# A change to a kernel

A Trainium2 kernel in raw Bass. Each change is traced through the code before it is run; then its result is given, and at the end why.

## The inputs

From the reference program:

~~~python
D_MODEL = 1024
BATCH = 1
SEQ = 2048
DEPTH = 2
GRID_W = 64
CTX_LEN = 256
N_EVEN = (DEPTH + 1) // 2
N_ODD = DEPTH // 2
MLA_HEADS = 8
MLA_Q_LORA = 256
MLA_KV_LORA = 128
MLA_NOPE = 64
MLA_ROPE = 32
MLA_V = 64
MLA_WIDTH = MLA_HEADS * MLA_V
ML_HEADS = 4
ML_WIDTH = D_MODEL // 2
ML_HEAD_DIM = ML_WIDTH // ML_HEADS
ML_CONV = 3
ML_CHUNK = 128
AB_IN = MLA_Q_LORA + MLA_KV_LORA + MLA_ROPE + MLA_WIDTH + 2 * ML_WIDTH
AB_MIX = MLA_WIDTH + ML_WIDTH
NA_HEADS = 8
NA_HEAD_DIM = 64
NA_WIDTH = NA_HEADS * NA_HEAD_DIM
WIN_R = 8
WIN_C = 16
GQA_HEADS = 8
GQA_KV_HEADS = 2
GQA_HEAD_DIM = 64
GQA_WIDTH = GQA_HEADS * GQA_HEAD_DIM
GQA_KV_WIDTH = GQA_KV_HEADS * GQA_HEAD_DIM
CD_IN = 4 * NA_WIDTH + GQA_WIDTH + 2 * GQA_KV_WIDTH + GQA_WIDTH
CD_MIX = NA_WIDTH + GQA_WIDTH
Q_BLOCK = 128
ROPE_BASE = 10000.0
EPS = 1e-6
kernel_name = 'hybrid_mla_mlstm_natten_gqa_dit'
~~~

The reference program's inputs, by name, type and shape:

~~~text
x: float32 [1, 2048, 1024]
c: float32 [1, 1024]
ctx: float32 [1, 256, 1024]
c_ctx: float32 [1024]
w_mod: float32 [2, 1024, 3072]
b_mod: float32 [2, 3072]
g_norm: float32 [2, 1024]
ab_w_in: float32 [1, 1024, 1952]
ab_w_out: float32 [1, 1024, 1024]
mla_g_q: float32 [1, 256]
mla_w_uq: float32 [1, 256, 768]
mla_g_kv: float32 [1, 128]
mla_w_ukv: float32 [1, 128, 1024]
ml_conv_w: float32 [1, 3, 512]
ml_conv_b: float32 [1, 512]
ml_w_q: float32 [1, 4, 128, 128]
ml_w_k: float32 [1, 4, 128, 128]
ml_w_v: float32 [1, 4, 128, 128]
ml_w_gate: float32 [1, 2, 1536, 8]
ml_b_gate: float32 [1, 2, 8]
ml_g_head: float32 [1, 512]
ml_skip: float32 [1, 512]
cd_w_in: float32 [1, 1024, 3328]
cd_w_out: float32 [1, 1024, 1024]
na_rpb: float32 [1, 8, 15, 31]
gqa_g_q: float32 [1, 64]
gqa_g_k: float32 [1, 64]
g_final: float32 [1024]
~~~

## The kernel

This version passes the check below. Parts that the changes do not touch are left out, as marked.

~~~python
from contextlib import ExitStack
import numpy as np
import concourse.bass as bass
from concourse import mybir
F32 = mybir.dt.float32
BF16 = mybir.dt.bfloat16
F32R = mybir.dt.float32r
ALU = mybir.AluOpType
ACT = mybir.ActivationFunctionType
AX = mybir.AxisListType
P = 128
D = 1024
KD = D // P
SEQ = 2048
CTX = 256
T = SEQ + CTX
CH = 256
NLAT = SEQ // CH
# ... lines 19 to 21 left out
TILES = T // P
HEADS = 8
MLA_Q, MLA_KV, NOPE, ROPE, VD = 256, 128, 64, 32, 64
MLA_D = NOPE + ROPE
ML_HEADS, ML_D, ML_W = 4, 128, 512
AB_IN = MLA_Q + MLA_KV + ROPE + HEADS * VD + 2 * ML_W
NA_W, GQA_W, KV_HEADS = 512, 512, 2
KV_W = KV_HEADS * 64
CD_IN = 4 * NA_W + 2 * GQA_W + 2 * KV_W
# ... lines 31 to 33 left out
class Scope:
    def __init__(self, nc, stack, stage):
        self.nc, self.stack, self.stage, self.sems = nc, stack, stage, []
        stack.callback(self.clear)
    def sb(self, name, shape, dt=F32):
        return self.stack.enter_context(self.nc.sbuf_tensor(f"{self.stage}_{name}", shape, dt))
    def ps(self, name, shape, dt=F32):
        return self.stack.enter_context(self.nc.psum_tensor(f"{self.stage}_{name}", shape, dt))
    def sem(self, name):
        self.sems.append(self.nc.alloc_semaphore(name=f"{self.stage}_{name}"))
        return self.sems[-1]
    def clear(self):
        if self.sems:
            self.nc.clear_and_free_semaphores(self.sems)
            self.nc.all_engine_barrier()
def loop_address(eng, value):
    held = eng.snap(value)
    eng.to_reg(held * 4)
    return held
# ... lines 53 to 57 left out
def reduced(x):
    return x.bitcast(F32R)
def modulation(nc, d):
    with ExitStack() as stack:
# ... lines 62 to 67 left out
        acc = s.ps("acc", [2, 6, 512])
        cond_in, silu_done, bias_in = s.sem("cond_in"), s.sem("silu_done"), s.sem("bias_in")
        w_in = [s.sem(f"w_in{k}") for k in range(4)]
# ... lines 71 to 73 left out
        def _(sp):
# ... lines 75 to 81 left out
            with sp.Fori(0, 2) as l:
                used = [sp.snap(l * KD + k - 3 if k >= 4 else l * (k + 5)) for k in range(KD)]
                for k in range(KD):
                    sp.wait_ge(w_used, used[k])
                    sp.dma_start(w[:, k % 4, :],
                                 d["w_mod"][bass.ds(l, 1), k * P:(k + 1) * P, :].rearrange("a p n -> p (a n)")
                                 ).then_inc(w_in[k % 4], 16)
# ... lines 89 to 93 left out
        def _(pe):
            pe.wait_ge(silu_done, 1)
            with pe.Fori(0, 2) as l:
                for k in range(KD):
                    pe.wait_ge(w_in[k % 4], l * 32 + 16 * (k // 4 + 1))
                    if k == 0:
                        pe.wait_ge(acc_free, l)
                    for n in range(6):
                        mm = nc.tensor.matmul(acc[:, n, :], act[:, k, :], w[:, k % 4, n * 512:(n + 1) * 512],
                                              start=k == 0, stop=k == KD - 1)
                    mm.then_inc(w_used, 1)
        @block.vector
        def _(v):
            v.wait_ge(bias_in, 64)
            for l in range(2):
                v.wait_ge(w_used, KD * (l + 1))
                nc.vector.tensor_tensor(out=out[:, l, :], in0=acc[:].rearrange("c a n -> c (a n)"), in1=bias[:, l, :],
                                        op=ALU.add).then_inc(acc_free, 1)
        @block.gpsimd
        def _(g):
            for l in range(2):
# ... lines 115 to 128 stand in the diff
        half = s.sb("half", [P, 2])
        stage = {"v": s.sb("stage_v", [P, 2, 1024]), "a": s.sb("stage_a", [P, 2, 1024])}
        vec = s.sb("vec", [P, 2, 2, KD])
        gn = s.sb("gn", [P, KD])
        gain = s.sb("gain", [P, NCH, KD])
# ... lines 134 to 140 stand in the diff
        trans_done, trans_free = s.sem("trans_done"), s.sem("trans_free")
        acc_done = {k: s.sem(f"acc_done_{k}") for k in "va"}
        acc_free = {k: s.sem(f"acc_free_{k}") for k in "va"}
        stored = {k: [s.sem(f"stored_{k}{j}") for j in range(2)] for k in "va"}
        groups_of = {False: lat_groups, True: ctx_groups}
        per = {k: sum(g[3] for g in lat_groups if g[0] == k) for k in "va"}
        sets = {k: sum(g[0] == k for g in lat_groups) for k in "va"}
        def numbered(n):
            count, group, found = {"v": 0, "a": 0}, {"v": 0, "a": 0}, []
            for g in groups_of[isinstance(n, int) and n == NLAT]:
                found.append((group[g[0]], count[g[0]], g))
# ... lines 152 to 162 stand in the diff
            for c in range(2):
                for what in range(2):
# ... lines 165 to 198 stand in the diff
            pe.sem_inc(acc_free["a"], 2)
            pe.sem_inc(trans_free, 2)
            def transposes(n, u):
                pe.wait_ge(xn_done, n * 2 + 2)
                for q in range(4):
                    pe.wait_ge(trans_free, n * 4 + q + 1)
                    for kk in range(2):
# ... lines 206 to 212 stand in the diff
                    for i in range(count):
                        pe.wait_ge(acc_free[lane], n * per[lane] + first + i + 1)
# ... lines 215 to 230 stand in the diff
                else:
                    products(n, u, groups[:middle])
                    transposes(n + 1, 1 - u)
# ... lines 234 to 271 stand in the diff
            over_chunks(a, chunk)
        @block.vector
        def _(v):
# ... lines 275 to 296 stand in the diff
                nc.vector.tensor_scalar(vec[:, 1, c, :], vec[:, 1, c, :], 1.0, None, ALU.add).then_inc(gain_a, 1)
            v.wait_ge(gain_a, 2)
            for n in range(NCH):
                c = n // NLAT
                nc.vector.tensor_tensor(out=gain[:, n, :], in0=vec[:, 1, c, :], in1=gn[:], op=ALU.mult
# ... lines 302 to 327 stand in the diff
        wuq = s.sb("wuq", [P, 2, HEADS * MLA_D])
        wuk, wuv = s.sb("wuk", [P, HEADS * NOPE]), s.sb("wuv", [P, HEADS * VD])
        cos, sin = s.sb("cos", [MLA_D, T]), s.sb("sin", [MLA_D, T])
# ... lines 331 to 347 left out
        acc = s.ps("acc", [P, 2, 512])
# ... lines 349 to 356 left out
        stored = [s.sem(f"stored{u}") for u in range(2)]
        STORES = 5
        block = stack.enter_context(nc.Block())
        @block.sync
        def _(sp):
            def load(n, u):
                at = n * CH
                if not isinstance(n, int):
                    at = sp.snap(at)
                sp.dma_start(c[:, u, :, :], d["p0"][0:384, bass.ds(at, CH)].rearrange("(j p) t -> p j t", p=P)
                             ).then_inc(c_in[u], 16)
                sp.dma_start(kr[:, u, :], d["p0"][384:384 + ROPE, bass.ds(at, CH)]).then_inc(c_in[u], 16)
            def chunk(n, u):
                free, at = n * STORES * 8 + u * STORES * 8, n * CH
                values = [n * 8 + 8, n + 1, n * 14 + 16]
                if not isinstance(n, int):
                    free, at, values = sp.snap(free), loop_address(sp, at), [sp.snap(x) for x in values]
                    sp.wait_ge(stored[1 - u], free)
# ... lines 375 to 401 left out
            for to, name in ((cos, "mla_cos"), (sin, "mla_sin"), (turn, "mla_turn")):
                sp.dma_start(to[:], d[name]).then_inc(const_in, 16)
# ... lines 404 to 475 left out
        def _(v):
# ... lines 477 to 480 left out
            def scale(n, u):
# ... lines 482 to 484 left out
                for j in range(3):
                    nc.vector.scalar_tensor_tensor(out=cn[:, u, j, :], in0=c[:, u, j, :], scalar=g[:, j:j + 1],
                                                   in1=inv[:, u, (j // 2) * CH:(j // 2) * CH + CH], op0=ALU.mult,
                                                   op1=ALU.mult).then_inc(cn_done, 1)
            def chunk(n, u):
                for h in range(HEADS):
                    v.wait_ge(rot_done, n * 8 + h + 1)
                    nc.vector.tensor_tensor(out=qr[:, u, h, :], in0=rot[0:MLA_D, h % 2, 0:CH],
                                            in1=sin[:, bass.ds(n * CH, CH)], op=ALU.mult).then_inc(turned, 1)
                    nc.vector.tensor_tensor(out=qc[:, u, h, :], in0=qs[:, u, h, :], in1=cos[:, bass.ds(n * CH, CH)],
                                            op=ALU.mult).then_inc(kept, 1)
# ... lines 496 to 501 left out
                nc.vector.tensor_tensor(out=krot[:, u, :], in0=rotk[0:ROPE, 0:CH], in1=sink[:, bass.ds(n * CH, CH)],
                                        op=ALU.mult).then_inc(turnedk, 1)
                nc.vector.tensor_tensor(out=kc[:, u, :], in0=kr[:, u, :], in1=cosk[:, bass.ds(n * CH, CH)],
                                        op=ALU.mult).then_inc(keptk, 1)
# ... lines 506 to 526 left out
def attention(nc, d, name, dim, q_src, k_src, v_src, gate_src, mix, with_ctx):
    with ExitStack() as stack:
        s = Scope(nc, stack, name)
# ... lines 530 to 533 left out
        steps = [(c, j) for c, (_, _, keys) in enumerate(q_chunks) for j in keys]
        pieces = [(t, j * 512, min(512, T - j * 512)) for t in range(SEQ // P) for j in range(5)]
        if with_ctx:
            pieces += [(t, SEQ, CTX) for t in range(SEQ // P, TILES)]
        NS, NP, NQ, QT = len(steps), len(pieces), len(q_chunks), heads_q // P
        scale = float(dim) ** -0.5
        NEGS = 2 if with_ctx else 1
# ... lines 541 to 547 stand in the diff
            carried.setdefault(carriers[i * len(carriers) // NP], []).append(i)
        stacked = 2 * dim <= P
        SPLITS = 6
        SKIP = -NS % (RS // 2)
# ... lines 552 to 557 left out
        k_raw, q_raw, v_raw = s.sb("k_raw", [dim, T]), s.sb("q_raw", [dim + 1, heads_q]), s.sb("v_raw", [P, TILES, VD])
# ... lines 559 to 561 left out
        ident = s.sb("ident", [P, P])
        prob = s.sb("prob", [P, RP, 512])
        prob_high, prob_low = s.sb("prob_high", [P, RS, 512]), s.sb("prob_low", [P, RS, 512])
        part = s.sb("part", [P, 2, NP])
        neg = s.sb("neg", [P, 2, QT])
        row = s.sb("row", [QT, 2, P])
        gate = s.sb("gate", [VD, 2, 512])
        inv, share, out = s.sb("inv", [VD, 512]), s.sb("share", [VD, 512]), s.sb("out", [VD, 2, 512])
        first = s.ps("first", [P, 2, 512])
        score = s.ps("score", [P, 2, 512])
        acc = s.ps("acc", [P, 2, 512])
        turned = s.ps("turned", [QT, 512])
        made, ident_in = s.sem("made"), s.sem("ident_in")
        qkv_in = [s.sem(f"qkv_in{u}") for u in range(2)]
        gate_in = [s.sem(f"gate_in{u}") for u in range(2)]
        stored = [s.sem(f"stored{u}") for u in range(2)]
# ... lines 578 to 585 left out
        def over_heads(eng, body):
            body(0, 0, True, True)
            with eng.Fori(0, HEADS // 2 - 1) as i:
                body(i * 2 + 1, 1, False, True)
                body(i * 2 + 2, 0, False, True)
            body(HEADS - 1, 1, False, False)
# ... lines 592 to 598 stand in the diff
                    sp.wait_ge(kb_done, wait[1])
                sp.dma_start(k_raw[:], k_src[bass.ds(h, 1), :, :].rearrange("a r t -> (a r) t")
# ... lines 601 to 640 stand in the diff
            for b in range(2):
                sp.wait_ge(stored[b], 16 * HEADS * NQ // 2)
        @block.tensor
        def _(pe):
# ... lines 645 to 647 left out
            def find(h, u, i):
                t, col, wide = pieces[i]
                pe.wait_ge(first_free, h * NP + i + 1)
                nc.tensor.matmul(first[:, i % 2, 0:wide], qb[:, t * P:(t + 1) * P], kb[:, col:col + wide],
                                 start=True, stop=True).then_inc(first_done, 1)
            def turn(h, u):
                pe.wait_ge(neg_done, h * NEGS + NEGS)
                pe.wait_ge(row_done, h)
                nc.tensor.transpose(turned[:, 0:P], neg[:, u, :], ident[:]).then_inc(turn_done, 1)
            def scores(h, u, g):
                c, j = steps[g]
                col, wide, _ = q_chunks[c]
# ... lines 660 to 663 left out
                for i, (ks, qs, rows) in enumerate(products):
                    mm = nc.tensor.matmul(score[:, n % 2, 0:wide], reduced(ks[0:rows, u, j * P:(j + 1) * P]),
                                          reduced(qs[0:rows, u, col:col + wide]), start=i == 0, stop=i == len(products) - 1)
                mm.then_inc(score_done, 1)
            def values(h, u, g):
                c, j = steps[g]
                col, wide, keys = q_chunks[c]
# ... lines 671 to 674 left out
                to = acc[:, (u * NQ + c) % 2, 0:wide]
                nc.tensor.matmul(to, reduced(v_high[:, u, j, :]), reduced(prob_high[:, n, 0:wide]),
# ... lines 677 to 701 left out
            pe.wait_ge(ident_in, 16)
# ... lines 703 to 709 left out
        def _(a):
# ... lines 711 to 714 left out
            def again(h, u):
                a.wait_ge(split_done, h * SPLITS + 1)
                nc.scalar.copy(reduced(k_high[dim:2 * dim, u, :]), k_high[0:dim, u, :]).then_inc(again_done, 1)
                a.wait_ge(split_done, h * SPLITS + 4)
                nc.scalar.copy(reduced(q_rest[0:dim, u, :]), q_high[0:dim, u, :]).then_inc(again_done, 1)
            def part_high(h, u, g, is_first):
                wide = q_chunks[steps[g][0]][1]
# ... lines 722 to 725 left out
                nc.scalar.copy(reduced(prob_high[:, slot(u, g), 0:wide]), prob[:, n % RP, 0:wide]).then_inc(high_done, 1)
            def head(h, u, is_first, more):
                a.wait_ge(row_in[u], h * 8 - u * 8 + 16)
                nc.scalar.copy(reduced(q_max[dim:dim + 1, u, :]), q_raw[dim:dim + 1, :]).then_inc(row_set, 1)
# ... lines 730 to 853 left out
        gate = s.sb("gate", [P, 2, D])
        gf = s.sb("gf", [P, D])
        ssq, ms, rstd, half = (s.sb(n, [P, 2, 2]) for n in ("ssq", "ms", "rstd", "half"))
        acc = s.ps("acc", [P, 2, D])
        w_in, gate_in, half_done = s.sem("w_in"), s.sem("gate_in"), s.sem("half_done")
        m_in = [s.sem(f"m_in{u}") for u in range(2)]
        stored = [s.sem(f"stored{u}") for u in range(2)]
# ... lines 861 to 875 left out
            def load(at, u):
                sp.dma_start(m[:, u, :, :], mix[:, bass.ds(at, CH)].rearrange("(k p) t -> p k t", p=P)).then_inc(m_in[u], 16)
                sp.dma_start(x[:, u, :, :], x_src[bass.ds(at, CH), :].rearrange("(a p) n -> p a n", p=P)).then_inc(m_in[u], 16)
# ... lines 879 to 945 left out
def gqa_qkv(nc, d):
    with ExitStack() as stack:
        s = Scope(nc, stack, "gqa")
        NT = 5
# ... lines 950 to 960 left out
        stored = [s.sem(f"stored{u}") for u in range(2)]
# ... lines 962 to 964 left out
        STORES = 7
        LOADS = 3
# ... lines 967 to 969 left out
            def load(at, u):
                q_at = SEQ - CH if isinstance(at, int) and at == SEQ else at
                sp.dma_start(c[:, u, 0:4, :], d["gq"][:, bass.ds(q_at, CH)].rearrange("(j p) t -> p j t", p=P)
                             ).then_inc(c_in[u], 16)
                sp.dma_start(c[:, u, 4, :], d["gk"][:, bass.ds(at, CH)]).then_inc(c_in[u], 16)
                sp.dma_start(vt[:, u, :, :], d["gv"][bass.ds(at, CH), :].rearrange("(a p) n -> p a n", p=P)
                             ).then_inc(c_in[u], 16)
# ... lines 977 to 1067 left out
NA_TILES = WIN_R * GRID_W // P + 1
# ... lines 1069 to 1071 left out
BIAS_W = 128
MASKED = -1e30
def na_window(t):
    last = SEQ // P - NA_TILES
# ... lines 1076 to 1079 left out
def neighbourhood(nc, d):
    with ExitStack() as stack:
        s = Scope(nc, stack, "na")
        NU = SEQ // P
        q, k = s.sb("q", [64, 2, SEQ]), s.sb("k", [64, 2, T])
        v_ = s.sb("v", [P, 2, TILES, P])
        gate, out = s.sb("gate", [64, 2, SEQ]), s.sb("out", [64, 2, SEQ])
        ident, zeros = s.sb("ident", [P, P]), s.sb("zeros", [P, HEADS * 19 * BIAS_W // P])
# ... lines 1088 to 1096 left out
        trans = s.ps("trans", [P, 2, 512])
        acc = s.ps("acc", [P, 2, 512])
        made, zeros_out, table_out, const_in = s.sem("made"), s.sem("zeros_out"), s.sem("table_out"), s.sem("const_in")
        head_in = [s.sem(f"head_in{u}") for u in range(2)]
        stored = [s.sem(f"stored{u}") for u in range(2)]
# ... lines 1102 to 1106 left out
        LOADS = 6
# ... lines 1108 to 1120 left out
            def load(h, u):
                sp.dma_start(k[:, u, :], d["nak"][bass.ds(h * 64, 64), :]).then_inc(head_in[u], 16)
                sp.dma_start(q[:, u, :], d["naq"][bass.ds(h * 64, 64), 0:SEQ]).then_inc(head_in[u], 16)
                sp.dma_start(v_[:, u, :, 0:64], d["nav"][:, bass.ds(h * 64, 64)].rearrange("(j p) n -> p j n", p=P)
                             ).then_inc(head_in[u], 16)
                sp.dma_start(gate[:, u, :], d["gate_na"][bass.ds(h * 64, 64), 0:SEQ]).then_inc(head_in[u], 16)
                table = d["na_table"]
                for b in range(2):
                    source = bass.AP(tensor=table.tensor, offset=table.offset + h * (19 * BIAS_W) + (1 - b) * BIAS_W,
                                     ap=[[1, GRID_W], [BIAS_W, NA_DIFFS], [1, GRID_W]])
                    sp.dma_start(raw[b * GRID_W:(b + 1) * GRID_W, u, :, :], source).then_inc(head_in[u], 16)
# ... lines 1132 to 1286 left out
def mlstm_chunks(nc, d, s, gi, gf):
    H = ML_HEADS
    R = GATE_ROWS
# ... lines 1290 to 1299 left out
    acc = s.ps("acc", [P, 2, 512])
# ... lines 1301 to 1306 left out
    stored = [s.sem(f"stored{u}") for u in range(2)]
# ... lines 1308 to 1441 left out
def mlstm_scans(nc, d, s, gi, gf):
    R = GATE_ROWS
# ... lines 1444 to 1447 left out
    ident = s.sb("ident", [P, P])
    cols = s.sb("cols", [P, 2, TILES, R])
# ... lines 1450 to 1554 left out
def mlstm_recurrence(nc, d):
    with ExitStack() as stack:
        s = Scope(nc, stack, "mlr")
        H, R = ML_HEADS, GATE_ROWS
# ... lines 1559 to 1565 left out
        cols = s.sb("cols", [P, 2 * TILES * R])
# ... lines 1567 to 1572 left out
        stored = [[s.sem(f"stored{dr}{u}") for u in range(2)] for dr in range(2)]
# ... lines 1574 to 1606 left out
            def load(dr, u, tile, start):
                into = loaded[dr][u]
                sp.dma_start(rows[:, dr, u, :], d["ml_rows"][dr, bass.ds(tile, 1), :].rearrange("o n -> (o n)")
                             .partition_broadcast(P)).then_inc(into, 16)
                sp.dma_start(kt[:, dr, u, :], d["lk"][bass.ds(tile, 1)].rearrange("o p n -> (o p) n")).then_inc(into, 16)
                sp.dma_start(qt[:, dr, u, :], d["lq"][bass.ds(tile, 1)].rearrange("o p n -> (o p) n")).then_inc(into, 16)
                sp.dma_start(ktok[:, dr, u, :], d["ltok"][0, bass.ds(start, P), :]).then_inc(into, 16)
                sp.dma_start(vt[:, dr, u, :, 0:P], by_head(d["ltok"][1, bass.ds(start, P), :])).then_inc(into, 16)
            def store(at, done, u):
                for dr in range(2):
                    sp.wait_ge(h_made[dr], done)
                    sp.dma_start(d["hd"][dr, bass.ds(at, 1)].rearrange("o p n -> (o p) n"), hd[:, dr, u, :]
                                 ).then_inc(stored[dr][u], 16)
# ... lines 1620 to 1737 left out
def mlstm_output(nc, d):
    with ExitStack() as stack:
# ... lines 1740 to 1742 left out
        h, centred, square, root, rstd, normed, skipped = (s.sb(n, [P, 2, ML_W]) for n in (
            "h", "centred", "square", "root", "rstd", "normed", "skipped"))
# ... lines 1745 to 1750 left out
        stored = [s.sem(f"stored{u}") for u in range(2)]
# ... lines 1752 to 1772 left out
            def store(n, u):
                at, done = n * CH, n + 3
                if not isinstance(n, int):
                    at, done = loop_address(sp, at), sp.snap(done)
                sp.wait_ge(out_made, done)
                for a in range(2):
                    sp.dma_start(d["mix0"][512:, bass.ds(at, CH)][:, a * P:(a + 1) * P].rearrange("(h p) l -> p h l", p=P),
                                 out[:, u, a, :].rearrange("p (h l) -> p h l", h=H)).then_inc(stored[u], 16)
# ... lines 1781 to 1798 left out
        def _(v):
            def chunk(n, u):
# ... lines 1801 to 1806 left out
                nc.vector.tensor_tensor(out=centred[:], in0=h[:], in1=mu[:], op=ALU.subtract).then_inc(centred_made, 1)
                v.wait_ge(root_made, n + 1)
                nc.vector.reciprocal(rstd[:], root[:]).then_inc(rstd_made, 1)
                v.wait_ge(rstd_made, n + 1)
                v.wait_ge(added, n * H)
                nc.vector.tensor_tensor(out=normed[:], in0=centred[:], in1=rstd[:], op=ALU.mult).then_inc(normed_made, 1)
# ... lines 1813 to 1815 left out
                for k in range(H):
                    head = slice(k * P, (k + 1) * P)
                    nc.vector.scalar_tensor_tensor(out=out[:, u, :, head], in0=normed[:, :, head], scalar=gain[:, k:k + 1],
                                                   in1=skipped[:, :, head], op0=ALU.mult, op1=ALU.add).then_inc(added, 1)
# ... lines 1820 to 1827 left out
        def _(a):
            def chunk(n, u):
                a.wait_ge(loaded[u], n * 48 - u * 48 + 96)
                a.wait_ge(added, n * H)
                for k in range(H):
                    head = slice(k * P, (k + 1) * P)
                    ins = nc.scalar.activation(skipped[:, :, head], xc[:, u, :, head], ACT.Copy, scale=skip[:, k:k + 1])
                ins.then_inc(skip_made, 1)
# ... lines 1836 to 1845 left out
        def _(pe):
            def chunk(n, u):
                for x, total, ready, free, done in ((h, mu, h_made, centred_made, mu_done),
                                                    (square, var, square_made, root_made, var_done)):
                    pe.wait_ge(ready, n + 1)
                    pe.wait_ge(free, n)
                    for a in range(2):
                        mm = nc.tensor.matmul(total[:, a, :], mean[:], x[:, a, :], start=True, stop=True)
                    mm.then_inc(done, 1)
# ... lines 1855 to 1864 left out
def shape_constants():
    def rotary(rows, first, dim):
# ... lines 1867 to 1872 left out
        for base in range(first, rows, dim):
# ... lines 1874 to 1882 left out
    c = {"ident": np.eye(P, dtype=np.float32)}
# ... lines 1884 to 1887 left out
    for t in (0, 1, 2, SEQ // P - 2, SEQ // P - 1):
        first, var = na_window(t)
        assert first - t == NA_OFFSETS[var]
        for b in range(2):
            row = 2 * t + b
            top = min(max(row - WIN_R // 2, 0), ROWS - WIN_R)
            for j in range(NA_TILES):
                for a in range(2):
                    if top <= 2 * (first + j) + a < top + WIN_R:
                        for col in range(GRID_W):
                            left = min(max(col - WIN_C // 2, 0), GRID_W - WIN_C)
                            mask[var, b, col, j, a, left:left + WIN_C] = 0.0
# ... lines 1900 to 1904 left out
def build(nc, ins, out, scratch_kind="Internal", stages=(0, 99)):
    d = dict(ins)
    for name, shape in SCRATCH.items():
        if name not in d:
# ... lines 1909 to 1922 stand in the diff
        lambda: output(nc, d, 1, d["mix1"], d["cd_w_out"][0], d["x1"], out[0], False, True),
    ]
    for step in steps[stages[0]:stages[1]]:
        step()
def kernel(**inputs):
# ... lines 1928 to 1931 left out
    laid["x_all"] = np.concatenate([laid["x"][0], laid["ctx"][0]], axis=0)
# ... lines 1933 to 1935 left out
    arrays, ins = {}, {}
    for name, a in laid.items():
        arrays[f"in_{name}_dram"] = a = np.ascontiguousarray(a)
        ins[name] = nc.dram_tensor(f"in_{name}_dram", a.shape, mybir.dt.from_np(a.dtype), kind="ExternalInput").ap()
    out = nc.dram_tensor("out_0_dram", (1, SEQ, D), F32, kind="ExternalOutput").ap()
    build(nc, ins, out)
    r = run(nc, [arrays], core_ids=[0])
    return r.results[0]["out_0_dram"]
~~~

## The check

Each version is built for the chip and then run in the instruction-level simulator with its race detector on. The run must end, and the outputs must be finite and agree with the reference within bounds. A version can fail by a data race, a semaphore race, a deadlock, NaN or inf, wrong values, a read of memory that it has not written, or a refusal by the build. The simulator fills memory that was never written with NaN and refuses most reads of bytes that still belong to an earlier tile. The race detector takes semaphore waits and drains, with what follows from them, as order. Queue order serves between TensorE's matmuls and transposes, except in the row-tile case below; on another engine it does not order a compute instruction's write after an earlier compute instruction's read, whatever the distance. It also counts as data races, when nothing orders them, two engines on one PSUM bank and 32-partition quadrant, reads included; two matmuls from different row tiles of one tiling mode into one bank and quadrant; and two Pool instructions in which different Q7 cores both read or both write the same 16 partitions, the cores being counted from each operand's start partition. A wait on an engine's compute instruction covers its earlier compute instructions. Most reads of SBUF or PSUM bytes last written under another tensor's name are refused, padding included.

## Change 1, to the kernel above

~~~diff
--- before.py
+++ after.py
@@ -115,14 +115,15 @@
                 g.wait_ge(acc_free, l + 1)
                 g.dma_start(d["mod"][l], out[:, l, :]).then_inc(out_done, 16)
             g.wait_ge(out_done, 32)
-def projection(nc, d, layer, x_src, w_src, width, lat_groups, ctx_groups):
+def projection(nc, d, layer, name, x_src, w_src, w_col, width, lat_groups, ctx_groups):
     with ExitStack() as stack:
-        s = Scope(nc, stack, f"proj{layer}")
-        w = s.sb("w", [P, KD, width])
+        s = Scope(nc, stack, name)
+        w_high, w_low = s.sb("w_high", [P, KD, width]), s.sb("w_low", [P, KD, width])
+        w_raw = s.sb("w_raw", [P, 2, width // 2])
         ident = s.sb("ident", [P, P])
-        x = s.sb("x", [P, 2, 2, D])
-        ht = s.sb("ht", [P, 2, KD, CH])
-        junk = s.sb("junk", [P, 2, D])
+        x = s.sb("x", [P, 2, D])
+        h_high, h_low, h_raw = s.sb("h_high", [P, 2, KD, CH]), s.sb("h_low", [P, 2, KD, CH]), s.sb("h_raw", [P, KD, CH])
+        junk = s.sb("junk", [P, 2, D], BF16)
         ssq = s.sb("ssq", [P, 2, 2])
         ms = s.sb("ms", [P, 2, 2])
         rstd = s.sb("rstd", [P, 2, 2])
@@ -134,7 +135,10 @@
         shift = s.sb("shift", [P, NCH, KD])
         trans = s.ps("trans", [P, 2, 512])
         acc = {"v": s.ps("acc_v", [P, 2, 512]), "a": s.ps("acc_a", [P, 2, 512])}
-        w_in, ident_in, vec_in = s.sem("w_in"), s.sem("ident_in"), s.sem("vec_in")
+        w_high_made, w_split, h_high_made, h_split = (s.sem(n) for n in (
+            "w_high_made", "w_split", "h_high_made", "h_split"))
+        w_in = [s.sem(f"w_in{u}") for u in range(2)]
+        ident_in, vec_in = s.sem("ident_in"), s.sem("vec_in")
         x_in = [s.sem(f"x_in{u}") for u in range(2)]
         gain_a, gain_done, shift_done, half_done = s.sem("gain_a"), s.sem("gain_done"), s.sem("shift_done"), s.sem("half_done")
         ssq_done, ms_done, rstd_done, xn_done = s.sem("ssq_done"), s.sem("ms_done"), s.sem("rstd_done"), s.sem("xn_done")
@@ -152,11 +156,13 @@
                 count[g[0]] += g[3]
                 group[g[0]] += 1
             return found
+        def buffer(lane, u, q):
+            return (u * sets[lane] + q) % 2
         middle = len(lat_groups) // 2
         block = stack.enter_context(nc.Block())
         @block.sync
         def _(sp):
-            sp.dma_start(x[:, 0, :, :], x_src[0:CH, :].rearrange("(a p) n -> p a n", p=P)).then_inc(x_in[0], 16)
+            sp.dma_start(x[:], x_src[0:CH, :].rearrange("(a p) n -> p a n", p=P)).then_inc(x_in[0], 16)
             sp.dma_start(ident[:], d["ident"]).then_inc(ident_in, 16)
             sp.dma_start(gn[:], d["g_norm"][layer].rearrange("(k p) -> p k", p=P),
                          allow_slow_non_contiguous=True).then_inc(vec_in, 16)
@@ -165,34 +171,39 @@
                     sp.dma_start(vec[:, what, c, :],
                                  d["mod"][layer, c, what * D:(what + 1) * D].rearrange("(k p) -> p k", p=P),
                                  allow_slow_non_contiguous=True).then_inc(vec_in, 16)
-            for k in range(KD):
-                sp.dma_start(w[:, k, :], w_src[k * P:(k + 1) * P, :]).then_inc(w_in, 16)
+            for i in range(2 * KD):
+                if i > 1:
+                    sp.wait_ge(w_split, i - 1)
+                at = w_col + (i % 2) * (width // 2)
+                sp.dma_start(w_raw[:, i % 2, :], w_src[i // 2 * P:(i // 2 + 1) * P, at:at + width // 2]
+                             ).then_inc(w_in[i % 2], 16)
             def chunk(n, u):
                 last = isinstance(n, int)
                 groups = numbered(n)
                 freed = [n * per[g[0]] + first + g[3] + 2 for _, first, g in groups]
-                used, at = n * 4, n * CH
+                used, at = n * 4 + 4, n * CH
                 if not last:
                     freed, used, at = [sp.snap(f) for f in freed], sp.snap(used), loop_address(sp, at)
                     sp.wait_ge(trans_done, used)
-                    sp.dma_start(x[:, 1 - u, :, :],
+                    sp.dma_start(x[:],
                                  x_src[bass.ds(at + CH, CH), :].rearrange("(a p) n -> p a n", p=P)
                                  ).then_inc(x_in[1 - u], 16)
                 for (q, first, (lane, kind, col, count, cols, dst)), value in zip(groups, freed):
                     sp.wait_ge(acc_free[lane], value)
-                    st = stage[lane][:, q % 2, :]
+                    b = buffer(lane, u, q)
+                    st = stage[lane][:, b, :]
                     if kind == "f":
                         sp.dma_start(dst[:, bass.ds(at, CH)].rearrange("(j p) t -> p j t", p=P),
                                      st[:, 0:count * CH].rearrange("p (j t) -> p j t", t=CH)
-                                     ).then_inc(stored[lane][q % 2], 16)
+                                     ).then_inc(stored[lane][b], 16)
                     else:
                         sp.dma_start(dst[bass.ds(at, CH), :].rearrange("(a p) n -> p a n", p=P),
                                      st[:, 0:2 * cols].rearrange("p (a n) -> p a n", a=2)
-                                     ).then_inc(stored[lane][q % 2], 16)
+                                     ).then_inc(stored[lane][b], 16)
             over_chunks(sp, chunk)
             for k in "va":
                 for j in range(2):
-                    sp.wait_ge(stored[k][j], 8 * (NLAT * sets[k] + sum(g[0] == k for g in ctx_groups)))
+                    sp.wait_ge(stored[k][j], 16 * ((NLAT * sets[k] + sum(g[0] == k for g in ctx_groups) + 1 - j) // 2))
         @block.tensor
         def _(pe):
             pe.sem_inc(acc_free["v"], 2)
@@ -206,7 +217,7 @@
                         for a in range(2):
                             k = 2 * q + kk
                             mm = nc.tensor.transpose(trans[:, q % 2, kk * CH + a * P:kk * CH + (a + 1) * P],
-                                                     x[:, u, a, k * P:(k + 1) * P], ident[:])
+                                                     x[:, a, k * P:(k + 1) * P], ident[:])
                     mm.then_inc(trans_done, 1)
             def products(n, u, groups):
                 for q, first, (lane, kind, col, count, cols, dst) in groups:
@@ -215,16 +226,20 @@
                         bank = acc[lane][:, (first + i) % 2, :]
                         for a in ([0, 1] if kind == "tt" else [i]):
                             for k in range(KD):
-                                if kind == "f":
-                                    mm = nc.tensor.matmul(bank[:, 0:CH], w[:, k, col + i * P:col + (i + 1) * P],
-                                                          ht[:, u, k, :], start=k == 0, stop=k == KD - 1)
-                                else:
-                                    to = a * cols if kind == "tt" else 0
-                                    mm = nc.tensor.matmul(bank[:, to:to + cols], ht[:, u, k, a * P:(a + 1) * P],
-                                                          w[:, k, col:col + cols], start=k == 0, stop=k == KD - 1)
+                                for j, (w, h) in enumerate(((w_high, h_high), (w_high, h_low), (w_low, h_high))):
+                                    first_of, last_of = k == 0 and j == 0, k == KD - 1 and j == 2
+                                    if kind == "f":
+                                        mm = nc.tensor.matmul(
+                                            bank[:, 0:CH], w[:, k, col + i * P:col + (i + 1) * P].bitcast(F32R),
+                                            h[:, u, k, :].bitcast(F32R), start=first_of, stop=last_of)
+                                    else:
+                                        to = a * cols if kind == "tt" else 0
+                                        mm = nc.tensor.matmul(
+                                            bank[:, to:to + cols], h[:, u, k, a * P:(a + 1) * P].bitcast(F32R),
+                                            w[:, k, col:col + cols].bitcast(F32R), start=first_of, stop=last_of)
                         mm.then_inc(acc_done[lane], 1)
             def chunk(n, u):
-                pe.wait_ge(trans_free, n * 4 + 6)
+                pe.wait_ge(h_split, n + 1)
                 groups = numbered(n)
                 if isinstance(n, int):
                     products(n, u, groups)
@@ -234,38 +249,41 @@
                     products(n, u, groups[middle:])
             pe.wait_ge(ident_in, 16)
             transposes(0, 0)
-            pe.wait_ge(w_in, 16 * KD)
+            pe.wait_ge(w_split, 2 * KD)
             over_chunks(pe, chunk)
-        def leave(eng, lane, n, groups, move):
+        def leave(eng, lane, n, u, groups, move):
             for q, first, (of, kind, col, count, cols, dst) in groups:
                 if of != lane:
                     continue
-                eng.wait_ge(stored[lane][q % 2], n * (8 * sets[lane]) + 16 * (q // 2))
+                b = buffer(lane, u, q)
+                if not (isinstance(n, int) and n == 0 and q < 2):
+                    eng.wait_ge(stored[lane][b], n * (8 * sets[lane]) + 8 * (q - b))
                 wide = {"f": CH, "t": cols, "tt": 2 * cols}[kind]
                 for i in range(count):
                     eng.wait_ge(acc_done[lane], n * per[lane] + first + i + 1)
-                    move(stage[lane][:, q % 2, i * wide:(i + 1) * wide], acc[lane][:, (first + i) % 2, 0:wide]
+                    move(stage[lane][:, b, i * wide:(i + 1) * wide], acc[lane][:, (first + i) % 2, 0:wide]
                          ).then_inc(acc_free[lane], 1)
         @block.scalar
         def _(a):
             def silu(out, in_):
                 return nc.scalar.activation(out, in_, ACT.Silu)
             def modulate(n, u):
+                a.wait_ge(h_split, n)
                 for q in range(4):
                     a.wait_ge(trans_done, n * 4 + q + 1)
                     for kk in range(2):
                         k = 2 * q + kk
-                        ins = nc.scalar.activation(ht[:, u, k, :], trans[:, q % 2, kk * CH:(kk + 1) * CH], ACT.Identity,
+                        ins = nc.scalar.activation(h_raw[:, k, :], trans[:, q % 2, kk * CH:(kk + 1) * CH], ACT.Identity,
                                                    scale=gain[:, bass.ds(n, 1), k], bias=shift[:, bass.ds(n, 1), k])
                     ins.then_inc(trans_free, 1)
             def chunk(n, u):
                 groups = numbered(n)
                 if isinstance(n, int):
-                    leave(a, "a", n, groups, silu)
+                    leave(a, "a", n, u, groups, silu)
                 else:
-                    leave(a, "a", n, groups[:middle], silu)
+                    leave(a, "a", n, u, groups[:middle], silu)
                     modulate(n + 1, 1 - u)
-                    leave(a, "a", n, groups[middle:], silu)
+                    leave(a, "a", n, u, groups[middle:], silu)
             a.wait_ge(gain_done, NCH)
             a.wait_ge(shift_done, NCH)
             modulate(0, 0)
@@ -275,22 +293,27 @@
             def normalise(n, u):
                 v.wait_ge(x_in[u], (n - u) * 8 + 16)
                 for a in range(2):
-                    nc.vector.tensor_tensor_reduce(junk[:, a, :], x[:, u, a, :], x[:, u, a, :], 1.0, 0.0, ALU.mult,
+                    nc.vector.tensor_tensor_reduce(junk[:, a, :], x[:, a, :], x[:, a, :], 1.0, 0.0, ALU.mult,
                                                    ALU.add, ssq[:, u, a:a + 1]).then_inc(ssq_done, 1)
                 v.wait_ge(ssq_done, n * 2 + 2)
                 nc.vector.tensor_scalar(ms[:, u, :], ssq[:, u, :], 1.0 / D, EPS, ALU.mult, ALU.add).then_inc(ms_done, 1)
                 v.wait_ge(rstd_done, n + 1)
                 for a in range(2):
-                    nc.vector.tensor_scalar(x[:, u, a, :], x[:, u, a, :], rstd[:, u, a:a + 1], None, ALU.mult
+                    nc.vector.tensor_scalar(x[:, a, :], x[:, a, :], rstd[:, u, a:a + 1], None, ALU.mult
                                             ).then_inc(xn_done, 1)
             def chunk(n, u):
                 groups = numbered(n)
                 if isinstance(n, int):
-                    leave(v, "v", n, groups, nc.vector.tensor_copy)
+                    leave(v, "v", n, u, groups, nc.vector.tensor_copy)
                 else:
-                    leave(v, "v", n, groups[:1], nc.vector.tensor_copy)
+                    leave(v, "v", n, u, groups[:1], nc.vector.tensor_copy)
                     normalise(n + 1, 1 - u)
-                    leave(v, "v", n, groups[1:], nc.vector.tensor_copy)
+                    leave(v, "v", n, u, groups[1:-1], nc.vector.tensor_copy)
+                    high(n + 1, 1 - u)
+                    leave(v, "v", n, u, groups[-1:], nc.vector.tensor_copy)
+            def high(n, u):
+                v.wait_ge(trans_free, n * 4 + 6)
+                nc.vector.tensor_copy(reduced(h_high[:, u, :, :]), h_raw[:]).then_inc(h_high_made, 1)
             nc.vector.memset(half[:], -0.5).then_inc(half_done, 1)
             v.wait_ge(vec_in, 80)
             for c in range(2):
@@ -302,26 +325,38 @@
                                         ).then_inc(gain_done, 1)
                 nc.vector.tensor_copy(shift[:, n, :], vec[:, 0, c, :]).then_inc(shift_done, 1)
             normalise(0, 0)
+            high(0, 0)
+            for i in range(2 * KD):
+                half_no = slice(i % 2 * (width // 2), (i % 2 + 1) * (width // 2))
+                v.wait_ge(w_in[i % 2], 16 * (i // 2) + 16)
+                nc.vector.tensor_copy(reduced(w_high[:, i // 2, half_no]), w_raw[:, i % 2, :]).then_inc(w_high_made, 1)
+                v.wait_ge(w_high_made, i + 1)
+                nc.vector.tensor_tensor(out=reduced(w_low[:, i // 2, half_no]), in0=w_raw[:, i % 2, :],
+                                        in1=w_high[:, i // 2, half_no], op=ALU.subtract).then_inc(w_split, 1)
             over_chunks(v, chunk)
         @block.gpsimd
         def _(g):
             def root(n, u):
                 g.wait_ge(ms_done, n + 1)
                 nc.gpsimd.tensor_tensor(out=rstd[:, u, :], in0=ms[:, u, :], in1=half[:], op=ALU.pow).then_inc(rstd_done, 1)
+                g.wait_ge(h_high_made, n + 1)
+                nc.gpsimd.tensor_tensor(out=reduced(h_low[:, u, :, :]), in0=h_raw[:], in1=h_high[:, u, :, :],
+                                        op=ALU.subtract).then_inc(h_split, 1)
             g.wait_ge(half_done, 1)
             over_chunks(g, root)
 def proj0_groups(d):
     o = MLA_Q + MLA_KV + ROPE
     return [("v", "f", 0, 4, P, d["p0"]), ("a", "f", o, 4, P, d["gate0"]),
             ("v", "f", o + 512, 4, P, d["u"]), ("a", "f", o + 1024, 4, P, d["z"])]
-def proj1_groups(d):
+def na_groups(d):
     n = NA_W
-    g0, gk = 4 * n, 4 * n + GQA_W
     nk, nv = ("v", "f", n, 4, P, d["nak"]), ("v", "t", 2 * n, 2, n, d["nav"])
-    gkk, gv = ("v", "f", gk, 1, P, d["gk"]), ("v", "tt", gk + KV_W, 1, KV_W, d["gv"])
-    lat = [("v", "f", 0, 4, P, d["naq"]), nk, ("a", "f", 3 * n, 4, P, d["gate_na"]), ("v", "f", g0, 4, P, d["gq"]),
-           ("a", "f", gk + 2 * KV_W, 4, P, d["gate_gqa"]), nv, gkk, gv]
-    return lat, [nk, nv, gkk, gv]
+    return [("v", "f", 0, 4, P, d["naq"]), nk, nv], [nk, nv]
+def rest_groups(d):
+    g = NA_W
+    gkk, gv = ("v", "f", g + GQA_W, 1, P, d["gk"]), ("v", "tt", g + GQA_W + KV_W, 1, KV_W, d["gv"])
+    return [("a", "f", 0, 4, P, d["gate_na"]), ("v", "f", g, 4, P, d["gq"]),
+            ("a", "f", g + GQA_W + 2 * KV_W, 4, P, d["gate_gqa"]), gkk, gv], [gkk, gv]
 def mla_qkv(nc, d):
     with ExitStack() as stack:
         s = Scope(nc, stack, "mla")
@@ -541,7 +576,7 @@
         LAG, RP, RS = 6, 4, 8
         ends = {sum(len(x[2]) for x in q_chunks[:c + 1]) - 1 + LAG: c for c in range(NQ)}
         TURN = 68
-        PREPARE = 15
+        PREPARE = 13
         carriers = [g for g in range(PREPARE + 1, TURN - 1) if not any(e <= g < e + 3 for e in ends)]
         carried = {}
         for i in range(NP):
@@ -592,7 +627,7 @@
         block = stack.enter_context(nc.Block())
         @block.sync
         def _(sp):
-            def load(h, u, wait):
+            def load(h, feature, u, wait):
                 if wait is not None:
                     sp.wait_ge(split_done, wait[0])
                     sp.wait_ge(qb_done, wait[1])
@@ -601,40 +636,40 @@
                              ).then_inc(qkv_in[u], 16)
                 sp.dma_start(q_raw[0:dim, :], q_src[bass.ds(h, 1), :, 0:heads_q].rearrange("a r t -> (a r) t")
                              ).then_inc(qkv_in[u], 16)
-                sp.dma_start(v_raw[:], v_src[:, bass.ds(h * VD, VD)].rearrange("(j p) n -> p j n", p=P)
+                sp.dma_start(v_raw[:], v_src[:, bass.ds(feature, VD)].rearrange("(j p) n -> p j n", p=P)
                              ).then_inc(qkv_in[u], 16)
-            def store(at, u, c, done):
+            def store(feature, u, c, done):
                 col, wide, _ = q_chunks[c]
                 b = (u * NQ + c) % 2
                 sp.wait_ge(out_done, done)
-                sp.dma_start(mix[bass.ds(at * VD, VD), col:col + wide], out[:, b, 0:wide]).then_inc(stored[b], 16)
+                sp.dma_start(mix[bass.ds(feature, VD), col:col + wide], out[:, b, 0:wide]).then_inc(stored[b], 16)
             def head(h, u, is_first, more):
-                at = h if isinstance(h, int) else sp.snap(h)
                 free = [h * SPLITS + SPLITS, h + 1]
                 gated = [h * NQ + c for c in range(NQ)]
                 done = [h * NQ + c + 3 for c in range(NQ)]
                 turned_at, last = h + 2, h * NQ + 2
-                before = h - 1
+                feature, before, after, after_feature = h * VD, (h - 1) * VD, h + 1, (h + 1) * VD
                 if not isinstance(h, int):
                     free = [sp.snap(x) for x in free]
-                    turned_at, last, before = sp.snap(turned_at), sp.snap(last), sp.snap(before)
+                    turned_at, last, after = sp.snap(turned_at), sp.snap(last), sp.snap(after)
+                    feature, before, after_feature = (loop_address(sp, x) for x in (feature, before, after_feature))
                     gated, done = [sp.snap(x) for x in gated], [sp.snap(x) for x in done]
                 if more:
-                    load(at + 1, 1 - u, free)
+                    load(after, after_feature, 1 - u, free)
                 if not is_first:
                     store(before, 1 - u, NQ - 1, last)
                 for c, (col, wide, _) in enumerate(q_chunks):
                     b = (u * NQ + c) % 2
                     sp.wait_ge(out_done, gated[c] + 1)
-                    sp.dma_start(gate[:, b, 0:wide], gate_src[bass.ds(at * VD, VD), col:col + wide]).then_inc(gate_in[b], 16)
+                    sp.dma_start(gate[:, b, 0:wide], gate_src[bass.ds(feature, VD), col:col + wide]).then_inc(gate_in[b], 16)
                     if c == 3 and more:
                         sp.wait_ge(row_done, turned_at)
                         sp.dma_start(q_raw[dim:dim + 1, :].rearrange("a (t n) -> a t n", n=P), row[:, 1 - u, :]
                                      ).then_inc(row_in[1 - u], 16)
                     if c < NQ - 1 or not more:
-                        store(at, u, c, done[c])
+                        store(feature, u, c, done[c])
             sp.dma_start(ident[:], d["ident"]).then_inc(ident_in, 16)
-            load(0, 0, None)
+            load(0, 0, 0, None)
             sp.wait_ge(row_done, 1)
             sp.dma_start(q_raw[dim:dim + 1, :].rearrange("a (t n) -> a t n", n=P), row[:, 0, :]).then_inc(row_in[0], 16)
             over_heads(sp, head)
@@ -1909,14 +1944,15 @@
             d[name] = nc.dram_tensor("scr_" + name, shape, F32, kind=scratch_kind).ap()
     steps = [
         lambda: modulation(nc, d),
-        lambda: projection(nc, d, 0, d["x_all"], d["ab_w_in"][0], AB_IN, proj0_groups(d), proj0_groups(d)),
+        lambda: projection(nc, d, 0, "proj0", d["x_all"], d["ab_w_in"][0], 0, AB_IN, proj0_groups(d), proj0_groups(d)),
         lambda: mla_qkv(nc, d),
         lambda: attention(nc, d, "mla_att", MLA_D, d["mq"], d["mk"], d["mv"], d["gate0"], d["mix0"], True),
         lambda: mlstm_inputs(nc, d),
         lambda: mlstm_recurrence(nc, d),
         lambda: mlstm_output(nc, d),
         lambda: output(nc, d, 0, d["mix0"], d["ab_w_out"][0], d["x_all"], d["x1"], True, False),
-        lambda: projection(nc, d, 1, d["x1"], d["cd_w_in"][0], CD_IN, *proj1_groups(d)),
+        lambda: projection(nc, d, 1, "proj1", d["x1"], d["cd_w_in"][0], 0, 3 * NA_W, *na_groups(d)),
+        lambda: projection(nc, d, 1, "proj2", d["x1"], d["cd_w_in"][0], 3 * NA_W, CD_IN - 3 * NA_W, *rest_groups(d)),
         lambda: gqa_qkv(nc, d),
         lambda: attention(nc, d, "gqa_att", 64, d["dq"], d["dk"], d["dv"], d["gate_gqa"], d["mix1"][512:], False),
         lambda: neighbourhood(nc, d),
~~~

### Trace

1. The diff, in order.
 - `projection` signature: new `name`, `w_col`. `w` becomes `w_high`/`w_low` plus `w_raw`. `x` drops to one buffer. `ht` becomes `h_high`/`h_low` (2 slots) and `h_raw` (1 slot). `junk` becomes BF16.
 - Semaphores: `w_high_made`, `w_split`, `h_high_made`, `h_split`, `w_in[2]`.
 - `buffer(lane, u, q)` picks the stage slot. Store waits and the final counts change.
 - SP: weights load in 16 half rows; `used` becomes `n*4+4`.
 - PE: three F32R products per k; the chunk waits on `h_split`.
 - `leave` takes `u`. ACT writes `h_raw`. Vector gains `high` and the weight split. Pool gains the `h_low` subtract.
 - Groups: layer 1 is split into `na_groups` and `rest_groups`, with one more `projection` call.
 - Attention: `PREPARE` 15 to 13; SP addresses become `feature` values.

2. Space, worst case `proj0`, width 1952. `w_high`+`w_low` take 2·8·1952·4 = 124928; `w_raw` 7808; `ident` 512; `x` 8192; `h_high`+`h_low` 32768; `h_raw` 8192; `junk` 4096; the two stages 16384. The sum is 202880, and the small vectors add under 1 KiB. The Trainium skill's SBUF page gives about 208 KiB = 212992 usable. It fits with about 9 KiB left. The other widths, 1536 and 1792, are smaller.

3. Weight staging. Load i waits `w_split >= i-1`. Slot i%2 was last read by split i-2, whose increment makes the count i-1. Vector waits `w_in[i % 2] >= 16*(i//2)+16`, so one DMA is in flight per semaphore. The subtract waits `w_high_made >= i+1` before reading `w_high`. PE waits `w_split >= 16`. The halves 976, 896 and 768 are exact and cover every column.

4. Startup: can SP or Vector block the other? SP sends x, `ident` and the vectors first, then waits for `w_split` at i=2. Vector runs `normalise(0)`, then `high(0,0)`, which waits `trans_free >= 6`: 2 initial plus 4 from ACT's `modulate(0,0)`. ACT needs `gain_done` and `shift_done`, both issued before `normalise(0)`, and `h_split >= 0`. PE runs `transposes(0,0)` before its `w_split` wait. Pool's root(0) gives `rstd` before waiting on `h_high_made`. No cycle.

5. Single `x`. For n=0, SP waits `trans_done >= 4` before loading chunk 1; for n=3, 16, which is all four groups of chunk 3. Those transposes waited on `xn_done`, which followed the `ssq` reads through `ssq_done`, `ms_done` and `rstd_done`. So the DMA follows every reader. `x_in[u]` wants 16, 16, 32, matching the alternate loads.

6. `h_raw`. `modulate(n)` waits `h_split >= n`, so Pool's subtract for n-1 has finished. That subtract waited on `h_high_made >= n`, so Vector's read is covered too. `high(n)` waits `trans_free >= 4n+6`, all four ACT quarters. Does `h_high[:, u]` in `high(n+1)` overwrite operands of chunk n-1? PE's products for n-1 precede transposes(n+1); ACT waits for those transposes, and Vector waits on ACT's increments. ACT also waited `h_split >= n+1`, covering Pool's earlier reads. Pool's `h_low` write follows through `h_high_made`. PE chunk n waits `h_split >= n+1`, which carries both halves.

7. Stage counts. With G = n·sets+q, `buffer` is G%2 as long as u is n's parity. Earlier stores in that slot number (G-b)/2, so the wait should be 8(G-b) = `n*8*sets + 8*(q-b)`. With sets=3: n=1, q=0, b=1 gives 16, one earlier store (G=1). n=2, q=1, b=1 gives 48, three stores (1, 3, 5). n=8, q=0 gives 192, twelve stores. The next store into a slot is issued only after the move that follows this wait, so increments of two DMAs cannot mix.

8. Final waits. `proj1` lane v: total 24+2=26, giving 208 for both slots. `proj2` lane v is 26 as well; lane a is 16, giving 128 each. `proj1` lane a has no group, so the waits are for 0. Is a constant wait of 0 legal? `pe.wait_ge(row_done, h)` is emitted with h=0 in the passing attention, so it is ordinary.

9. Progress in `proj2`, middle=2, mid-loop. PE: gate_na, gq, transposes(n+1), gate_gqa, gk, gv. Vector: nothing in `groups[:1]`, normalise(n+1), gq, gk, high(n+1), gv. PE may stall on gq until Vector has normalised. That needs the x load at the start of SP's chunk n, whose `trans_done` condition is already met, and Pool root(n+1), free once root(n) has ended. Then gq drains, PE transposes, ACT modulates (gate_na was left before), and ACT drains gate_gqa. gk follows, then `high` has its `trans_free`. The gv move (G=3n+2) needs gq's store (G=3n), for which SP waits only on gate_na and gq. It closes.

10. `proj1`, middle=1: PE naq, transposes, nk, nav; Vector naq, normalise, nk, high, nav. nav needs naq's store, already possible. `proj0`: Vector p0, normalise, u, high; ACT gate0, modulate, z. Both close. The last chunk drains everything in group order.

11. Columns. CD_IN is 3328. Layer 1's order was naq 0, nak 512, nav 1024, gate_na 1536, gq 2048, gk 2560, gv 2688, gate_gqa 2816. `rest_groups` relative to 1536 gives 0, 512, 1024, 1152, 1280, ending at 1792 = width. All match.

12. Operands. The F32R matmul operands are written through `reduced(...)` by Vector and Pool, all in SBUF; Pool touches no PSUM. Start is only at k=0, j=0 and stop only at k=7, j=2. For "tt", group a=1 starts after a=0 is complete. The PSUM page says `first_mm` clears bits and not data, so the first half survives. The dropped low·low term is tiny. `junk` in BF16 is never read; the sum goes to fp32 `ssq`. Whether the builder objects to that output dtype is not shown by any line, and the Trainium skill does not say.

13. Attention on SP. For h=0: feature 0, after 1, after_feature 64; `before` is -64 but `is_first` skips its use. For h=7: before 384, no load. In the loop `load(after, after_feature, 1 - u, free)` matches the new signature, and slots and waits are the same. More address registers are held; the printed lines show no limit.

14. `PREPARE = 13` moves the carriers' start from 16 to 14. The load of the next head is SP's first act in each head, so preparing two steps earlier adds no wait on later work in what is printed. Every piece still gets a carrier by `i * len(carriers) // NP`. The scheduling lines that use it are left out.

15. Weighing. No fault was found. The riskiest new access is ACT's overwrite of the single `h_raw`, closed by `a.wait_ge(h_split, n)`; next is the odd-count stage slot, closed by `8 * (q - b)`. What remains is the unseen use of `PREPARE`, register use on SP, and builder opinion on `junk` and on Pool's F32R output. The forecast is that it passes.

Verdict before the run: it passes the check (chance of passing: 82 in 100).

### Result

The version passed the check.

## Why change 1 passed

A near version failed with a semaphore race:

~~~text
SemaphoreRace: DVE (I-30461) waits for semaphore $124 proj1_stored_v0 >= 24, which can be met part-way through SP (I-14618) (incremented it to 32): on hardware the wait may pass before all of it has landed.
~~~

From that version to this one (the hunks that bear on the fault; 6 others are left out):

~~~diff
--- before.py
+++ after.py
@@ -157,4 +157,6 @@
                 group[g[0]] += 1
             return found
+        def buffer(lane, u, q):
+            return (u * sets[lane] + q) % 2
         middle = len(lat_groups) // 2
         block = stack.enter_context(nc.Block())
@@ -189,17 +191,18 @@
                 for (q, first, (lane, kind, col, count, cols, dst)), value in zip(groups, freed):
                     sp.wait_ge(acc_free[lane], value)
-                    st = stage[lane][:, q % 2, :]
+                    b = buffer(lane, u, q)
+                    st = stage[lane][:, b, :]
                     if kind == "f":
                         sp.dma_start(dst[:, bass.ds(at, CH)].rearrange("(j p) t -> p j t", p=P),
                                      st[:, 0:count * CH].rearrange("p (j t) -> p j t", t=CH)
-                                     ).then_inc(stored[lane][q % 2], 16)
+                                     ).then_inc(stored[lane][b], 16)
                     else:
                         sp.dma_start(dst[bass.ds(at, CH), :].rearrange("(a p) n -> p a n", p=P),
                                      st[:, 0:2 * cols].rearrange("p (a n) -> p a n", a=2)
-                                     ).then_inc(stored[lane][q % 2], 16)
+                                     ).then_inc(stored[lane][b], 16)
             over_chunks(sp, chunk)
             for k in "va":
                 for j in range(2):
-                    sp.wait_ge(stored[k][j], 8 * (NLAT * sets[k] + sum(g[0] == k for g in ctx_groups)))
+                    sp.wait_ge(stored[k][j], 16 * ((NLAT * sets[k] + sum(g[0] == k for g in ctx_groups) + 1 - j) // 2))
         @block.tensor
         def _(pe):
@@ -249,13 +252,15 @@
             pe.wait_ge(w_split, 2 * KD)
             over_chunks(pe, chunk)
-        def leave(eng, lane, n, groups, move):
+        def leave(eng, lane, n, u, groups, move):
             for q, first, (of, kind, col, count, cols, dst) in groups:
                 if of != lane:
                     continue
-                eng.wait_ge(stored[lane][q % 2], n * (8 * sets[lane]) + 16 * (q // 2))
+                b = buffer(lane, u, q)
+                if not (isinstance(n, int) and n == 0 and q < 2):
+                    eng.wait_ge(stored[lane][b], n * (8 * sets[lane]) + 8 * (q - b))
                 wide = {"f": CH, "t": cols, "tt": 2 * cols}[kind]
                 for i in range(count):
                     eng.wait_ge(acc_done[lane], n * per[lane] + first + i + 1)
-                    move(stage[lane][:, q % 2, i * wide:(i + 1) * wide], acc[lane][:, (first + i) % 2, 0:wide]
+                    move(stage[lane][:, b, i * wide:(i + 1) * wide], acc[lane][:, (first + i) % 2, 0:wide]
                          ).then_inc(acc_free[lane], 1)
         @block.scalar
~~~

The change splits layer 1, so lane v has `sets` = 3 in each part, where the passing kernel had 2 or 6. The near version picked the slot with `q % 2` and waited for `n * (8 * sets[lane]) + 16 * (q // 2)`. At n=1, q=0 that is 24. Slot 0 had received naq and nav in chunk 0, raising `proj1_stored_v0` to 16 and then 32. So 24 lies inside the second DMA's increment, as the message says: "can be met part-way through SP (I-14618) (incremented it to 32)". The vector copy could overwrite the stage while that store was still reading it.

The deciding rule is on the Trainium skill's DMA page: only the full 16 of a DMA means its data has landed, and an intermediate value does not.

`return (u * sets[lane] + q) % 2` lets the slot alternate across chunks, and `n * (8 * sets[lane]) + 8 * (q - b)` counts exactly the earlier stores in it. At n=1, q=0, b=1 the wait is 16 (nk's store); at q=1, b=0 it is 32 (naq and nav). Every wait is a multiple of 16. In the kernel before the change, even `sets` kept `8 * sets[lane]` a multiple of 16 and the slots balanced, which protected the same lines.

The trace in hindsight. The forecast was right. Step 7 decided it, numbering the stores across chunks and finding waits of 16, 48 and 192, all whole DMAs; step 8 closed the final counts at 208 and 128. Step 8 leaned on a left-out line: the definition of `turn` is printed, but not the call that would make `pe.wait_ge(row_done, h)` run with h=0. Step 14 also rested on left-out scheduling lines, and step 12 left the BF16 `junk` open. The pass settles, for build and simulator, the BF16 `junk` output, Pool's `reduced(h_low...)` output, the wait for 0 on the empty lane, SP's registers and `PREPARE = 13`. Behaviour on the chip was not run.

To carry over. When a change alters how many stores per chunk share two alternating slots, recompute for an odd count which slot each store uses and check that every wait on its DMA semaphore is 16 times the earlier stores there.
